# Input RMS scaling moved past the projection; gain vectors loaded as rows and transposed on the tensor engine

A Trainium2 kernel in raw Bass, reviewed for correctness before it was run.

## The reference

~~~python
import math
import jax, jax.numpy as jnp
from jax import lax
import numpy as np
D_MODEL = 1024
BATCH = 1
SEQ = 1024
DEPTH = 1
CHUNK = 64
D_MIX = D_MODEL
POOL_WIDTH = D_MIX // 2
POOL_WINDOWS = (2, 4, 8, 16)
POOL_GROUPS = len(POOL_WINDOWS)
POOL_CH = POOL_WIDTH // POOL_GROUPS
HEAD_DIM = 64
N_Q_HEADS = (D_MIX - POOL_WIDTH) // HEAD_DIM
N_KV_HEADS = 2
Q_PER_KV = N_Q_HEADS // N_KV_HEADS
WINDOW = 128
N_WIN_CHUNKS = WINDOW // CHUNK
D_FF = 4 * D_MODEL
Q_WIDTH = N_Q_HEADS * HEAD_DIM
KV_WIDTH = N_KV_HEADS * HEAD_DIM
IN_WIDTH = POOL_WIDTH + Q_WIDTH + 2 * KV_WIDTH
NORM_EPS = 1e-6
MASK_VALUE = -1e30
kernel_name = "hybrid_pool_swa_sink_alibi_trunk"
def rms_norm(x, g):
    xf = x.astype(jnp.float32)
    y = xf * lax.rsqrt(jnp.mean(xf * xf, axis=-1, keepdims=True) + NORM_EPS)
    return (y * g.astype(jnp.float32)).astype(x.dtype)
def alibi_slopes(n_heads):
    return jnp.asarray([2.0 ** (-8.0 * (h + 1) / n_heads) for h in range(n_heads)], dtype=jnp.float32)
def pool_mixer(u, pool_w, pool_scale):
    B, S, _ = u.shape
    ug = u.reshape(B, S, POOL_GROUPS, POOL_CH).astype(jnp.float32)
    cs = jnp.pad(jnp.cumsum(ug, axis=1), ((0, 0), (1, 0), (0, 0), (0, 0)))
    t = jnp.arange(S)
    outs = []
    for g, w in enumerate(POOL_WINDOWS):
        csg = cs[:, :, g]
        lo = jnp.maximum(t + 1 - w, 0)
        win_sum = csg[:, t + 1] - csg[:, lo]
        count = jnp.minimum(t + 1, w).astype(jnp.float32)[None, :, None]
        outs.append(win_sum / count - ug[:, :, g])
    pooled = jnp.stack(outs, axis=2).astype(u.dtype)
    mixed = jnp.einsum('bsgc,gcd->bsgd', pooled, pool_w)
    return mixed.reshape(B, S, POOL_WIDTH) * pool_scale
def swa_sink_attention(q, k, v, q_norm_g, k_norm_g, sinks):
    B, S = q.shape[:2]
    NC = S // CHUNK
    q = rms_norm(q, q_norm_g)
    k = rms_norm(k, k_norm_g)
    qc = q.reshape(B, NC, CHUNK, N_KV_HEADS, Q_PER_KV, HEAD_DIM)
    kc = k.reshape(B, NC, CHUNK, N_KV_HEADS, HEAD_DIM)
    vc = v.reshape(B, NC, CHUNK, N_KV_HEADS, HEAD_DIM)
    def band(xc):
        shifted = []
        for r in range(N_WIN_CHUNKS - 1, -1, -1):
            shifted.append(jnp.pad(xc, ((0, 0), (r, 0), (0, 0), (0, 0), (0, 0)))[:, :NC])
        return jnp.concatenate(shifted, axis=2)
    kb, vb = band(kc), band(vc)
    KL = N_WIN_CHUNKS * CHUNK
    s = jnp.einsum('bnikgd,bnjkd->bnkgij', qc, kb,
                   preferred_element_type=jnp.float32) * (1.0 / math.sqrt(HEAD_DIM))
    i_pos = jnp.arange(CHUNK)[:, None] + (N_WIN_CHUNKS - 1) * CHUNK
    j_pos = jnp.arange(KL)[None, :]
    dist = jnp.abs(i_pos - j_pos).astype(jnp.float32)
    slopes = alibi_slopes(N_Q_HEADS).reshape(N_KV_HEADS, Q_PER_KV)
    s = s - slopes[:, :, None, None] * dist
    key_chunk = jnp.arange(NC)[:, None] - (N_WIN_CHUNKS - 1) + jnp.arange(KL)[None, :] // CHUNK
    valid = key_chunk >= 0
    s = jnp.where(valid[None, :, None, None, None, :], s, MASK_VALUE)
    sink = sinks.astype(jnp.float32).reshape(N_KV_HEADS, Q_PER_KV)[None, None, :, :, None, None]
    m = jnp.maximum(jnp.max(s, axis=-1, keepdims=True), sink)
    p = jnp.exp(s - m)
    p = p / (jnp.sum(p, axis=-1, keepdims=True) + jnp.exp(sink - m))
    o = jnp.einsum('bnkgij,bnjkd->bnikgd', p.astype(vb.dtype), vb)
    return o.reshape(B, S, Q_WIDTH)
def setup_inputs(seed: int = 0) -> dict:
    key = jax.random.key(seed)
    ks = jax.random.split(key, 12)
    f32 = jnp.float32
    x = jax.random.normal(ks[0], (BATCH, SEQ, D_MODEL), f32)
    norm1_g = 1.0 + 0.05 * jax.random.normal(ks[1], (DEPTH, D_MODEL), f32)
    w_in = jax.random.normal(ks[2], (DEPTH, D_MODEL, IN_WIDTH), f32) * D_MODEL ** -0.5
    pool_w = jax.random.normal(ks[3], (DEPTH, POOL_GROUPS, POOL_CH, POOL_CH), f32) * POOL_CH ** -0.5
    pool_scale = 1.0 + 0.1 * jax.random.normal(ks[4], (DEPTH, POOL_WIDTH), f32)
    q_norm_g = 1.0 + 0.05 * jax.random.normal(ks[5], (DEPTH, HEAD_DIM), f32)
    k_norm_g = 1.0 + 0.05 * jax.random.normal(ks[6], (DEPTH, HEAD_DIM), f32)
    sinks = 0.5 * jax.random.normal(ks[7], (DEPTH, N_Q_HEADS), f32)
    w_out = jax.random.normal(ks[8], (DEPTH, D_MIX, D_MODEL), f32) * D_MIX ** -0.5
    norm2_g = 1.0 + 0.05 * jax.random.normal(ks[9], (DEPTH, D_MODEL), f32)
    w_up = jax.random.normal(ks[10], (DEPTH, D_MODEL, D_FF), f32) * D_MODEL ** -0.5
    w_down = jax.random.normal(ks[11], (DEPTH, D_FF, D_MODEL), f32) * D_FF ** -0.5
    return {"x": x, "norm1_g": norm1_g, "w_in": w_in, "pool_w": pool_w,
            "pool_scale": pool_scale, "q_norm_g": q_norm_g, "k_norm_g": k_norm_g,
            "sinks": sinks, "w_out": w_out, "norm2_g": norm2_g,
            "w_up": w_up, "w_down": w_down}
def reference(x, norm1_g, w_in, pool_w, pool_scale, q_norm_g, k_norm_g, sinks,
              w_out, norm2_g, w_up, w_down):
    B, S, _ = x.shape
    for l in range(DEPTH):
        h = rms_norm(x, norm1_g[l])
        proj = jnp.einsum('bsd,de->bse', h, w_in[l])
        u = proj[..., :POOL_WIDTH]
        q = proj[..., POOL_WIDTH:POOL_WIDTH + Q_WIDTH].reshape(B, S, N_Q_HEADS, HEAD_DIM)
        k = proj[..., POOL_WIDTH + Q_WIDTH:POOL_WIDTH + Q_WIDTH + KV_WIDTH].reshape(B, S, N_KV_HEADS, HEAD_DIM)
        v = proj[..., POOL_WIDTH + Q_WIDTH + KV_WIDTH:].reshape(B, S, N_KV_HEADS, HEAD_DIM)
        a = pool_mixer(u, pool_w[l], pool_scale[l])
        b = swa_sink_attention(q, k, v, q_norm_g[l], k_norm_g[l], sinks[l])
        x = x + jnp.einsum('bse,ed->bsd', jnp.concatenate([a, b], axis=-1), w_out[l])
        h2 = rms_norm(x, norm2_g[l])
        hid = jnp.square(jax.nn.relu(jnp.einsum('bsd,df->bsf', h2, w_up[l])))
        x = x + jnp.einsum('bsf,fd->bsd', hid, w_down[l])
    return x
_drawn_inputs = setup_inputs
def setup_inputs(seed=0):
    import zlib
    import numpy as np
    out = dict(_drawn_inputs(seed))
    spreads = {}
    factors = {'q_norm_g': 7.525, 'k_norm_g': 7.373, 'sinks': 8.0}
    for name, (base, spread) in spreads.items():
        noise = np.random.default_rng([zlib.crc32(name.encode()), seed]).standard_normal(out[name].shape)
        drawn = base * np.exp(spread * noise) if base else spread * noise
        out[name] = __import__('jax').numpy.asarray(drawn.astype(out[name].dtype))
    for name, factor in factors.items():
        out[name] = (out[name] * factor).astype(out[name].dtype)
    return out
~~~

## The kernel before

This version passed the check below.

Parts that the change does not touch are left out, as marked.

~~~python
import concourse.bass as bass
from concourse import mybir
from contextlib import ExitStack
F32 = mybir.dt.float32
F32R = mybir.dt.float32r
BF16 = mybir.dt.bfloat16
ALU = mybir.AluOpType
ACT = mybir.ActivationFunctionType
AX = mybir.AxisListType
P = 128
BANK = 512
HI, LO = 0, 1
def hybrid_trunk(nc, x, norm1_g, w_in, pool_w, pool_scale, q_norm_g, k_norm_g, sinks,
                 w_out, norm2_g, w_up, w_down, out):
    SEQ, D = x.shape[1], x.shape[2]
    IN_W = w_in.shape[2]
    GROUPS = pool_w.shape[1]
    POOL_W = pool_scale.shape[1]
    HD = q_norm_g.shape[1]
    NQ = sinks.shape[1]
    D_FF = w_up.shape[2]
    CHUNK = HD
    Q_W = NQ * HD
    KT = D // P
    NT = SEQ // P
    NCH = 2 * NT
    PAIRS = NQ // 2
    WINDOWS = [2 << g for g in range(GROUPS)]
    HALO = WINDOWS[-1]
    EPS = 1e-6
    MASK = -1e30
    FC = 4
    CH_FF = FC * P
    NC_FF = D_FF // CH_FF
# ... lines 35 to 42 left out
    with ExitStack() as ctx:
        def sem(name):
            return ctx.enter_context(nc.semaphore(name))
        act = ctx.enter_context(nc.sbuf_tensor("act", [P, 2, KT, SEQ], F32R))
        act_f = act[:, :, :, :].bitcast(F32)
        WGT = 2 * KT * IN_W
        wgt = ctx.enter_context(nc.sbuf_tensor("wgt", [P, WGT], F32R))
# ... lines 50 to 53 left out
        DNW = 2 * FC * BANK
# ... lines 55 to 57 left out
        UPW = 2 * KT * P
# ... lines 59 to 61 left out
        FREE = 16336
        mem = ctx.enter_context(nc.sbuf_tensor("mem", [P, FREE], F32))
        at = [0]
        def take(words):
# ... lines 66 to 68 left out
            return a
        def view(a, words):
            return mem[:, a:a + words]
        KV_W = 2 * P
        UB = HALO + P
# ... lines 74 to 86 left out
        keys_T = view(b, CHUNK + SEQ); b += CHUNK + SEQ
        q_diag = view(b, 2 * PAIRS * P).rearrange("p (c t n) -> p c t n", c=2, t=PAIRS); b += 2 * PAIRS * P
        u_T = view(b, GROUPS * UB).rearrange("p (g s) -> p g s", g=GROUPS); b += GROUPS * UB
        win_a = view(b, GROUPS * UB).rearrange("p (g s) -> p g s", g=GROUPS); b += GROUPS * UB
        win_b = view(b, 3 * UB).rearrange("p (g s) -> p g s", g=3); b += 3 * UB
        assert b <= a_B + 4 * D
        scores = [view(a_C + i * BANK, BANK).rearrange("p (t j) -> p t j", t=PAIRS) for i in range(2)]
        probs_T = [view(a_C + D + i * BANK, BANK) for i in range(2)]
        values = view(a_C + 2 * D, 8 * P).rearrange("p (r c n) -> p r c n", r=4, c=2)
        x_norm = view(a_xn, D)
        bias = view(a_bp, BANK).rearrange("p (t j) -> p t j", t=PAIRS)
        pool_map = view(a_bp + BANK, BANK).rearrange("p (g n) -> p g n", g=GROUPS)
        junk = view(a_junk, D // 2).bitcast(BF16)
        w_in_stage = ([view(a_C + i * IN_W, IN_W) for i in range(2)] + [view(a_A, IN_W)]
                      + [view(a_B + i * IN_W, IN_W) for i in range(3)])
        w_out_stage = [view(a, D) for a in (a_ws, a_ws + D, a_x, a_x + D, a_xn)]
        W_OUT_SLOT = [0, 1, 2, 3, 4, 0, 1, 4]
        dist = view(a_ws, P)
        resid = ([view(a_x + i * D, D) for i in range(2)] + [view(a_A + i * D, D) for i in range(2)]
                 + [view(a_B + i * D, D) for i in range(4)])
        norm2_row = view(a_bp, D)
        up_stage = [view(a_C + i * D, D).rearrange("p (k n) -> p k n", k=KT) for i in range(2)]
        relu_buf = [view(a_C + 2 * D + i * BANK, BANK) for i in range(2)]
        down_stage = [view(a_ws, 2 * D).rearrange("p (f n) -> p f n", f=FC),
                      view(a_xn, 2 * D).rearrange("p (f n) -> p f n", f=FC)]
        ident = view(take(P), P)
        small = lambda n: view(take(n), n)
        g1 = small(KT)
        q_gain, k_gain = small(1), small(1)
        neg_sink = small(PAIRS)
        pool_sc = small(GROUPS)
        minus_half = small(10)
        edge = small(GROUPS * HALO).rearrange("p (g j) -> p g j", g=GROUPS)
        NH = NQ + 2
        ssq, var, rinv = small(2 * NT), small(2 * NT), small(2 * NT)
        h_ssq, h_var, h_rinv = small(NH), small(NH), small(NH)
        pair = lambda: [small(PAIRS) for _ in range(2)]
        smax, neg_max, sink_gap, sink_exp, row_sum, denom, inv_den = (pair() for _ in range(7))
        bank = [ctx.enter_context(nc.psum_tensor(f"bank{i}", [P, BANK], F32)) for i in range(8)]
        KV_B, Q_B, U_B = 2, 3, 4
        XT_B = [[0, 1], [5, 6]]
        UT_B, QT_B, KT_B = 0, 1, 7
        MIX_B, SC_B, OUT_B = 0, [5, 6], [7, 1]
        TOK_B = [2, 3, 4, 0]
        Z_B = [1, 7]
        gain1_in, consts_in = sem("gain1_in"), sem("consts_in")
        x_in = [sem(f"x_in{i}") for i in range(2)]
        resid_in = [sem(f"resid_in{i}") for i in range(NT)]
        norm2_in = sem("norm2_in")
        w_in_in = [sem(f"w_in_in{i}") for i in range(6)]
        w_out_in = [sem(f"w_out_in{i}") for i in range(5)]
        up_in = [sem(f"up_in{i}") for i in range(2)]
        down_in = [sem(f"down_in{i}") for i in range(2)]
        stored = sem("stored")
        zeroed, setup_pool, setup_dve, setup_done = sem("zeroed"), sem("setup_pool"), sem("setup_dve"), sem("setup_done")
        pads_ready = sem("pads_ready")
        sumsq_ready, var_ready, rinv_ready, x_norm_ready = sem("sumsq_ready"), sem("var_ready"), sem("rinv_ready"), sem("x_norm_ready")
        xT_done, xT_hi, xT_lo = sem("xT_done"), sem("xT_hi"), sem("xT_lo")
        w_in_hi, w_in_lo = sem("w_in_hi"), sem("w_in_lo")
        rows_hi, rows_lo = sem("rows_hi"), sem("rows_lo")
        up_hi, up_lo = sem("up_hi"), sem("up_lo")
        in_done = sem("in_done")
        kv_copied, q_copied, u_copied = sem("kv_copied"), sem("q_copied"), sem("u_copied")
        squares_ready, h_ssq_ready, h_var_ready, h_rinv_ready, qk_ready = (sem(n) for n in (
            "squares_ready", "h_ssq_ready", "h_var_ready", "h_rinv_ready", "qk_ready"))
        values_ready = sem("values_ready")
        uT_done, qT_done, kT_done = sem("uT_done"), sem("qT_done"), sem("kT_done")
        halo_ready, u_T_ready, q_diag_ready, keys_ready = sem("halo_ready"), sem("u_T_ready"), sem("q_diag_ready"), sem("keys_ready")
        win_step, windows_ready, pool_step, pooled_ready = sem("win_step"), sem("windows_ready"), sem("pool_step"), sem("pooled_ready")
        mix_done, mix_hi, mix_lo = sem("mix_done"), sem("mix_hi"), sem("mix_lo")
        scores_done, biased, max_ready, negmax_ready, gap_ready = (sem(n) for n in (
            "scores_done", "biased", "max_ready", "negmax_ready", "gap_ready"))
        exp_done, denom_ready, inv_ready, probs_ready = (sem(n) for n in (
            "exp_done", "denom_ready", "inv_ready", "probs_ready"))
        pT_done, pT_copied, pv_done, att_hi, att_lo = (sem(n) for n in (
            "pT_done", "pT_copied", "pv_done", "att_hi", "att_lo"))
        tok_done, tok_added = sem("tok_done"), sem("tok_added")
        z_done, relu_done, sq_done, hid_hi, hid_lo = (sem(n) for n in (
            "z_done", "relu_done", "sq_done", "hid_hi", "hid_lo"))
        N_CONST = 7 + GROUPS
        HALF = SEQ // 2
        ORDER = [(2 * p + i, h) for p in range(FC // 2) for h in range(2) for i in range(2)]
        NZ = len(ORDER)
        NTOK = 2 * NT
        def tile(t):
            return slice(t * P, (t + 1) * P)
        block = ctx.enter_context(nc.Block())
        @block.sync
        def _(sp):
            def load_x(t):
                if t >= 2:
                    sp.wait_ge(x_norm_ready, t - 1)
                sp.dma_start(x_slot[t % 2], x_t[t]).then_inc(x_in[t % 2], 16)
            def load_w_in(k):
                if k >= 6:
                    sp.wait_ge(w_in_lo, k - 5)
                sp.dma_start(w_in_stage[k % 6], w_in_k[k]).then_inc(w_in_in[k % 6], 16)
            def load_w_out(k):
# ... lines 185 to 193 left out
                        sp.dma_start(dst[s * HD:(s + 1) * HD, :], w_out[0, r:r + HD, :]).then_inc(done, 16)
            def load_up(slot, c, f):
                sp.dma_start(up_stage[slot], w_up_k[:, :, bass.ds(c * CH_FF + f * P, P)]).then_inc(up_in[slot], 16)
            def load_down(c, dh):
                sp.dma_start(down_stage[dh], w_down_c[c, :, :, dh * BANK:(dh + 1) * BANK]).then_inc(down_in[dh], 16)
            load_x(0)
            for k in range(6):
                load_w_in(k)
            load_x(1)
            for k in range(6, KT):
                load_w_in(k)
            with nc.allow_non_contiguous_dma(reason="small per-partition gains"):
                sp.dma_start(pool_sc, pool_scale[0].rearrange("(g p) -> p g", p=P)).then_inc(consts_in, 16)
                for s in range(2):
                    half = slice(s * HD, (s + 1) * HD)
                    sp.dma_start(q_gain[half, :], q_norm_g[0].rearrange("(p a) -> p a", a=1)).then_inc(consts_in, 16)
                    sp.dma_start(k_gain[half, :], k_norm_g[0].rearrange("(p a) -> p a", a=1)).then_inc(consts_in, 16)
                    sp.dma_start(neg_sink[half, :],
                                   sinks[0:1, s * PAIRS:(s + 1) * PAIRS].to_broadcast([HD, PAIRS])).then_inc(consts_in, 16)
                for g in range(GROUPS):
                    sp.dma_start(pool_map[:, g, :], pool_w_g[:, g, :]).then_inc(consts_in, 16)
            for t in range(2, NT):
                load_x(t)
            sp.wait_ge(setup_done, 1)
            load_w_out(0)
            load_w_out(1)
            sp.wait_ge(x_norm_ready, NT - 1)
            load_w_out(2)
            sp.wait_ge(x_norm_ready, NT)
            load_w_out(3)
            sp.wait_ge(xT_done, 2 * NT)
            load_w_out(4)
            for k in range(5, KT):
                load_w_out(k)
            sp.wait_ge(rows_lo, 4)
            for t in range(2):
                sp.dma_start(resid[t], x_t[t]).then_inc(resid_in[t], 16)
# ... lines 231 to 244 left out
            def chunk(c, first=False, last=False):
                U = c * FC
# ... lines 247 to 250 left out
                if first:
                    sp.wait_ge(xT_done, 4 * NT)
                sp.wait_ge(rows_lo, c * 2 + KT - 1)
                load_down(c, 0)
# ... lines 255 to 272 left out
        def _(pool):
            nc.gpsimd.memset(ident, 0.0).then_inc(setup_pool, 1)
            nc.gpsimd.memset(minus_half, -0.5).then_inc(setup_pool, 1)
            pool.wait_ge(setup_pool, 2)
            nc.gpsimd.affine_select(out=ident, in_=ident, compare_op=ALU.not_equal, fill=1.0, base=0,
                                    pattern=[[-1, P]], channel_multiplier=1).then_inc(setup_pool, 1)
            for s in range(2):
                pool.wait_ge(setup_pool, 3 + s)
                nc.gpsimd.iota(dist[s * HD:(s + 1) * HD, :], [[-1, P]], base=CHUNK, channel_multiplier=1,
                               allow_small_or_imprecise_dtypes=True).then_inc(setup_pool, 1)
            pool.wait_ge(setup_pool, 5)
            nc.gpsimd.iota(edge, [[0, GROUPS], [1, HALO]], base=1, channel_multiplier=0,
                           allow_small_or_imprecise_dtypes=True).then_inc(setup_pool, 1)
            pool.wait_ge(setup_pool, 6)
            def inverse_rms(T):
                pool.wait_ge(sumsq_ready, T + 1)
                nc.gpsimd.tensor_scalar(out=var[:, T:T + 1], in0=ssq[:, T:T + 1], scalar1=1.0 / D, scalar2=EPS,
                                        op0=ALU.mult, op1=ALU.add).then_inc(var_ready, 1)
                pool.wait_ge(var_ready, T + 1)
                nc.gpsimd.tensor_tensor(out=rinv[:, T:T + 1], in0=var[:, T:T + 1], in1=minus_half[:, 0:1],
                                        op=ALU.pow).then_inc(rinv_ready, 1)
            def window_sums(t):
                pool.wait_ge(u_T_ready, t + 1)
# ... lines 296 to 308 left out
            def head_squares(t):
                pool.wait_ge(q_copied, t + 1)
                pool.wait_ge(kv_copied, t + 1)
                qk = qkv[:, 0:Q_W + P]
                nc.gpsimd.tensor_tensor(out=squares, in0=qk, in1=qk, op=ALU.mult).then_inc(squares_ready, 1)
            def head_inverse_rms(t):
                pool.wait_ge(h_ssq_ready, t + 1)
                nc.gpsimd.tensor_scalar(out=h_var, in0=h_ssq, scalar1=1.0 / HD, scalar2=EPS,
                                        op0=ALU.mult, op1=ALU.add).then_inc(h_var_ready, 1)
                pool.wait_ge(h_var_ready, t + 1)
                nc.gpsimd.tensor_tensor(out=h_rinv, in0=h_var, in1=minus_half, op=ALU.pow).then_inc(h_rinv_ready, 1)
# ... lines 320 to 334 left out
        def _(sc):
            def sum_squares(T, src):
                nc.scalar.activation(junk, src, ACT.Square, accum_out=ssq[:, T:T + 1]).then_inc(sumsq_ready, 1)
            def sum_squares_x(t):
                sc.wait_ge(x_in[t % 2], 16 * (t // 2 + 1))
                sum_squares(t, x_slot[t % 2])
            def sum_squares_x1(t):
                sc.wait_ge(tok_added, 2 * t + 2)
                sum_squares(NT + t, resid[t])
            def xT_high(T):
                t = T % NT
                for i in range(2):
                    sc.wait_ge(xT_done, 2 * T + i + 1)
                    src = bank[XT_B[T // NT][i]][:, :].rearrange("p (k n) -> p k n", k=4)
                    nc.scalar.activation(act[:, HI, 4 * i:4 * i + 4, tile(t)], src, ACT.Copy).then_inc(xT_hi, 1)
            def split_w_in(k):
                if k == 0:
                    sc.wait_ge(gain1_in, 16)
                sc.wait_ge(w_in_in[k % 6], 16 * (k // 6 + 1))
                nc.scalar.activation(w_in_s[:, k, HI, :], w_in_stage[k % 6], ACT.Copy,
                                     scale=g1[:, k:k + 1]).then_inc(w_in_hi, 1)
            def split_w_out(k):
                sc.wait_ge(in_done, KT * (NT - 1) + (2 * D * (k + 1) - 1) // (2 * IN_W) + 1)
                sc.wait_ge(w_out_in[W_OUT_SLOT[k]], w_out_count(k))
                nc.scalar.activation(w_out_s[:, k, HI, :], w_out_stage[W_OUT_SLOT[k]], ACT.Copy).then_inc(rows_hi, 1)
            def w_out_count(k):
                return sum(16 if j < KT // 2 else 32 for j in range(k + 1) if W_OUT_SLOT[j] == W_OUT_SLOT[k])
            def copy_in(t):
                if t >= 1:
                    sc.wait_ge(values_ready, t)
                    sc.wait_ge(uT_done, t)
                    sc.wait_ge(kT_done, t)
                sc.wait_ge(in_done, KT * (t + 1))
                nc.scalar.activation(qkv[:, Q_W:Q_W + KV_W], bank[KV_B][:, 0:KV_W], ACT.Copy).then_inc(kv_copied, 1)
                nc.scalar.activation(qkv[:, 0:Q_W].rearrange("p (t s d) -> p s t d", s=2, t=PAIRS),
                                     bank[Q_B][:, :].rearrange("p (s t d) -> p s t d", s=2, t=PAIRS),
                                     ACT.Copy).then_inc(q_copied, 1)
            def copy_u(t):
                nc.scalar.activation(u_tok, bank[U_B][:, :], ACT.Copy).then_inc(u_copied, 1)
            def evac_u(t):
                if t == 0:
                    sc.wait_ge(pads_ready, 1)
                sc.wait_ge(uT_done, t + 1)
                if t >= 1:
                    sc.wait_ge(pooled_ready, t)
                    sc.wait_ge(u_T_ready, t)
                    nc.scalar.activation(u_T[:, :, 0:HALO], u_T[:, :, P:P + HALO], ACT.Copy).then_inc(halo_ready, 1)
                    sc.wait_ge(halo_ready, t)
                nc.scalar.activation(u_T[:, :, HALO:UB], bank[UT_B][:, :].rearrange("p (g n) -> p g n", g=GROUPS),
                                     ACT.Copy).then_inc(u_T_ready, 1)
            def evac_qk(t):
                if t == 0:
# ... lines 387 to 389 left out
                for s in range(2):
                    half = slice(s * HD, (s + 1) * HD)
                    nc.scalar.activation(q_diag[half, :, :, half], src[half, :, :, :], ACT.Copy,
                                         scale=q_gain[half, :]).then_inc(q_diag_ready, 1)
                sc.wait_ge(kT_done, t + 1)
                nc.scalar.activation(keys_T[:, CHUNK + t * P:CHUNK + (t + 1) * P], bank[KT_B][:, 0:P], ACT.Copy,
                                     scale=k_gain).then_inc(keys_ready, 1)
            def evac_probs(t, cs=(0, 1)):
                for c in cs:
                    n = 2 * t + c
                    sc.wait_ge(pT_done, n + 1)
                    if t >= 1:
                        sc.wait_ge(pv_done, n - 1)
                    nc.scalar.activation(probs_T[c], bank[SC_B[c]][:, :], ACT.Copy).then_inc(pT_copied, 1)
            def mix_high(t):
                sc.wait_ge(mix_done, t + 1)
                for g in range(GROUPS):
                    nc.scalar.activation(act[:, HI, g, tile(t)], bank[MIX_B][:, g * P:(g + 1) * P], ACT.Copy,
                                         scale=pool_sc[:, g:g + 1]).then_inc(mix_hi, 1)
            def attention_high(t):
                for c in range(2):
# ... lines 411 to 414 left out
                    for s in range(2):
                        half = slice(s * HD, (s + 1) * HD)
                        nc.scalar.activation(act[half, HI, 4:8, tok], src[half, s, :, :], ACT.Copy).then_inc(att_hi, 1)
            def exponentials(t, cs=(0, 1)):
                for c in cs:
# ... lines 420 to 427 left out
            def split_up(slot, U):
                sc.wait_ge(up_in[slot], U * 8 + 16 if slot == 0 else U * 8 + 8)
                nc.scalar.activation(up_s[slot][:, HI, :, :], up_stage[slot], ACT.Copy).then_inc(up_hi, 1)
            def split_down(c, dh):
                sc.wait_ge(down_in[dh], c * 16 + 16)
                nc.scalar.activation(down_s[dh][:, HI, :, :], down_stage[dh], ACT.Copy).then_inc(rows_hi, 1)
            with nc.allow_non_contiguous_dma(reason="small per-partition gains"):
                sc.dma_start(g1, norm1_g[0].rearrange("(k p) -> p k", p=P)).then_inc(gain1_in, 16)
            sum_squares_x(0)
            split_w_in(0)
            xT_high(0)
            for k in range(1, KT):
                if k == 6:
                    sum_squares_x(1)
                split_w_in(k)
            for t in range(NT):
                if t + 1 < NT:
                    xT_high(t + 1)
                if t + 2 < NT:
                    sum_squares_x(t + 2)
                if t == NT - 1:
                    split_w_out(0)
                    split_w_out(1)
                if t >= 1:
                    evac_u(t - 1)
# ... lines 453 to 490 left out
            def chunk(c, first=False, last=False):
                for n, (f, h) in enumerate(ORDER):
                    N = c * NZ + n
# ... lines 494 to 502 left out
                    nc.scalar.activation(hid[:, f, HI, h * HALF:(h + 1) * HALF], relu_buf[n % 2],
                                         ACT.Copy).then_inc(hid_hi, 1)
                    if n in (2, 3):
                        split_up(n - 2, c * FC + n)
# ... lines 507 to 516 left out
        def _(dve):
            def xT_low(T):
                t = T % NT
                for i in range(2):
                    dve.wait_ge(xT_hi, 2 * T + i + 1)
                    src = bank[XT_B[T // NT][i]][:, :].rearrange("p (k n) -> p k n", k=4)
                    nc.vector.tensor_tensor(out=act[:, LO, 4 * i:4 * i + 4, tile(t)], in0=src,
                                            in1=act_f[:, HI, 4 * i:4 * i + 4, tile(t)],
                                            op=ALU.subtract).then_inc(xT_lo, 1)
            def normed_x(t):
                dve.wait_ge(rinv_ready, t + 1)
                if t >= 1:
                    dve.wait_ge(xT_done, 2 * t)
                nc.vector.tensor_scalar(out=x_norm, in0=x_slot[t % 2], scalar1=rinv[:, t:t + 1], scalar2=None,
                                        op0=ALU.mult).then_inc(x_norm_ready, 1)
            def normed_x1(t):
                T = NT + t
                dve.wait_ge(rinv_ready, T + 1)
                dve.wait_ge(xT_done, 2 * T)
                dve.wait_ge(tok_added, 2 * t + 2)
                if t == 0:
                    dve.wait_ge(norm2_in, 16)
                nc.vector.scalar_tensor_tensor(out=x_norm, in0=resid[t], scalar=rinv[:, T:T + 1], in1=norm2_row,
                                               op0=ALU.mult, op1=ALU.mult).then_inc(x_norm_ready, 1)
            def split_w_in(k):
                dve.wait_ge(w_in_hi, k + 1)
                nc.vector.scalar_tensor_tensor(out=w_in_s[:, k, LO, :], in0=w_in_stage[k % 6], scalar=g1[:, k:k + 1],
                                               in1=w_in_s[:, k, HI, :].bitcast(F32), op0=ALU.mult,
                                               op1=ALU.subtract).then_inc(w_in_lo, 1)
            def split_w_out(k):
                dve.wait_ge(rows_hi, k + 1)
                nc.vector.tensor_tensor(out=w_out_s[:, k, LO, :], in0=w_out_stage[W_OUT_SLOT[k]],
                                        in1=w_out_s[:, k, HI, :].bitcast(F32), op=ALU.subtract).then_inc(rows_lo, 1)
            def pooled(t):
                dve.wait_ge(win_step, 4 * t + 4)
                sums = [win_a[:, 0, :], win_b[:, 0, :], win_a[:, 2, :], win_b[:, 2, :]]
                if t == 0:
                    for g in range(GROUPS):
                        nc.vector.tensor_tensor(out=sums[g][:, HALO:2 * HALO], in0=sums[g][:, HALO:2 * HALO],
                                                in1=edge[:, g, :], op=ALU.mult).then_inc(pool_step, 1)
                    dve.wait_ge(pool_step, GROUPS)
                for g in range(GROUPS):
                    nc.vector.scalar_tensor_tensor(out=sums[g][:, HALO:UB], in0=sums[g][:, HALO:UB],
                                                   scalar=1.0 / WINDOWS[g], in1=u_T[:, g, HALO:UB],
                                                   op0=ALU.mult, op1=ALU.subtract).then_inc(
                                                       pooled_ready if g == GROUPS - 1 else pool_step, 1)
            def place_values(t):
                dve.wait_ge(kv_copied, t + 1)
                v = qkv[:, Q_W + P:Q_W + KV_W]
                nc.vector.tensor_copy(values[:, t % 4, 1, :], v)
# ... lines 567 to 571 left out
            def head_norm(t):
                dve.wait_ge(h_rinv_ready, t + 1)
                qk = qkv[:, 0:Q_W + P].rearrange("p (h d) -> p h d", d=HD)
                scale = h_rinv.rearrange("p (h a) -> p h a", a=1).to_broadcast([P, NH, HD])
                nc.vector.tensor_tensor(out=qk, in0=qk, in1=scale, op=ALU.mult).then_inc(qk_ready, 1)
            def softmax_head(t, cs=(0, 1)):
                for c in cs:
# ... lines 579 to 587 left out
                    nc.vector.scalar_tensor_tensor(out=neg_max[c], in0=smax[c], scalar=-1.0, in1=neg_sink,
                                                   op0=ALU.mult, op1=ALU.min).then_inc(negmax_ready, 1)
                    dve.wait_ge(negmax_ready, n + 1)
                    nc.vector.tensor_tensor(out=sink_gap[c], in0=neg_max[c], in1=neg_sink,
                                            op=ALU.subtract).then_inc(gap_ready, 1)
            def softmax_tail(t):
                for c in range(2):
# ... lines 595 to 601 left out
                    for pr in range(PAIRS):
                        nc.vector.tensor_scalar(out=scores[c][:, pr, :], in0=scores[c][:, pr, :],
                                                scalar1=inv_den[c][:, pr:pr + 1], scalar2=None,
                                                op0=ALU.mult).then_inc(probs_ready, 1)
            def mix_low(t):
                dve.wait_ge(mix_hi, GROUPS * (t + 1))
                for g in range(GROUPS):
                    nc.vector.scalar_tensor_tensor(out=act[:, LO, g, tile(t)], in0=bank[MIX_B][:, g * P:(g + 1) * P],
                                                   scalar=pool_sc[:, g:g + 1], in1=act_f[:, HI, g, tile(t)],
                                                   op0=ALU.mult, op1=ALU.subtract).then_inc(mix_lo, 1)
            def attention_low(t):
                for c in range(2):
# ... lines 614 to 635 left out
            def split_down(c, dh):
                dve.wait_ge(rows_hi, c * 2 + KT + dh + 1)
                nc.vector.tensor_tensor(out=down_s[dh][:, LO, :, :], in0=down_stage[dh],
                                        in1=down_s[dh][:, HI, :, :].bitcast(F32), op=ALU.subtract).then_inc(rows_lo, 1)
            dve.wait_ge(setup_pool, 6)
            steps = [0]
            def step(ins):
# ... lines 643 to 652 left out
            def window_edges():
                for g, w in enumerate(WINDOWS):
                    step(nc.vector.tensor_scalar(out=edge[:, g, :], in0=edge[:, g, :], scalar1=float(w), scalar2=None,
                                                 op0=ALU.min))
                step(nc.vector.reciprocal(edge, edge))
                for g, w in enumerate(WINDOWS):
                    step(nc.vector.tensor_scalar(out=edge[:, g, :], in0=edge[:, g, :], scalar1=float(w), scalar2=None,
                                                 op0=ALU.mult))
            normed_x(0)
            split_w_in(0)
            xT_low(0)
            for k in range(1, KT):
                if k == 6:
                    normed_x(1)
                split_w_in(k)
            xT_low(1)
            dve.wait_ge(w_in_lo, KT)
            nc.vector.memset(keys_T[:, 0:CHUNK], 0.0).then_inc(zeroed, 1)
            nc.vector.memset(q_diag, 0.0).then_inc(zeroed, 1)
            nc.vector.memset(u_T[:, :, 0:HALO], 0.0).then_inc(zeroed, 1)
# ... lines 673 to 675 left out
            dve.wait_ge(pads_ready, 1)
            dve.wait_ge(consts_in, 16 * N_CONST)
            step(nc.vector.tensor_scalar(out=q_gain, in0=q_gain, scalar1=HD ** -0.5, scalar2=None, op0=ALU.mult))
            nc.vector.tensor_scalar(out=neg_sink, in0=neg_sink, scalar1=-1.0, scalar2=None,
                                    op0=ALU.mult).then_inc(setup_done, 1)
            dve.wait_ge(setup_done, 1)
            for t in range(NT):
                if 1 <= t < NT - 1:
                    xT_low(t + 1)
                if t + 2 < NT:
                    normed_x(t + 2)
                if t == NT - 1:
                    for k in range(4):
                        split_w_out(k)
                if t >= 1:
                    pooled(t - 1)
                if t == NT - 1:
# ... lines 693 to 733 left out
            def chunk(c, first=False, last=False):
# ... lines 735 to 748 left out
                for dh in range(2):
                    for t in range(NT):
                        G = (c + 1) * NTOK + dh * NT + t
# ... lines 752 to 756 left out
            chunk(NC_FF - 1, last=True)
        @block.tensor
        def _(pe):
            def passes(out_ap, lhs, rhs, first, last):
                nc.tensor.matmul(out_ap, lhs[HI], rhs[HI], start=first, stop=False)
                nc.tensor.matmul(out_ap, lhs[HI], rhs[LO], start=False, stop=False)
                return nc.tensor.matmul(out_ap, lhs[LO], rhs[HI], start=False, stop=last)
            def transpose_x(T):
                stage = T // NT
                pe.wait_ge(x_norm_ready, T + 1)
                if T == 0:
                    pe.wait_ge(setup_pool, 6)
                if stage == 0 and T >= 3:
                    pe.wait_ge(mix_lo, GROUPS * (T - 2))
                    if T >= 4:
                        pe.wait_ge(att_lo, 4 * (T - 3))
                if stage == 0 and T == 1:
                    pe.wait_ge(xT_lo, 2)
                if stage == 1 and T > NT:
                    pe.wait_ge(xT_lo, 2 * T)
                for i in range(2):
                    for k in range(4):
                        last = nc.tensor.transpose(bank[XT_B[stage][i]][:, k * P:(k + 1) * P],
                                                   x_norm[:, (4 * i + k) * P:(4 * i + k + 1) * P], ident)
                    last.then_inc(xT_done, 1)
            def project_in(t, ks):
                lhs = lambda k: [act[:, part, k, tile(t)] for part in (HI, LO)]
                rhs = lambda k, a, n: [w_in_s[:, k, part, a:a + n] for part in (HI, LO)]
                for k in ks:
                    if k in (0, KT // 2):
                        pe.wait_ge(xT_lo, 2 * t + (1 if k == 0 else 2))
                    if t == 0:
                        pe.wait_ge(w_in_lo, k + 1)
                    first, stop = k == 0, k == KT - 1
                    if k == 0 and t >= 1:
                        pe.wait_ge(kv_copied, t)
                    passes(bank[KV_B][:, 0:KV_W], lhs(k), rhs(k, POOL_W + Q_W, KV_W), first, stop)
                    if k == 0 and t >= 1:
                        pe.wait_ge(q_copied, t)
                    passes(bank[Q_B][:, :], lhs(k), rhs(k, POOL_W, Q_W), first, stop)
                    if k == 0 and t >= 1:
                        pe.wait_ge(u_copied, t)
                    last = passes(bank[U_B][:, :], lhs(k), rhs(k, 0, POOL_W), first, stop)
                    last.then_inc(in_done, 1)
            def project_out(t, ks):
                for k in ks:
                    if k == 0:
# ... lines 804 to 806 left out
                        if t == 0:
                            pe.wait_ge(kv_copied, NT)
                            pe.wait_ge(q_copied, NT)
                        if t == 1:
                            pe.wait_ge(u_copied, NT)
                            pe.wait_ge(mix_lo, GROUPS * NT)
                        if t == NT - 1:
                            pe.wait_ge(mix_lo, GROUPS * NT)
                    if k == KT // 2:
                        pe.wait_ge(att_lo, 4 * (t + 1))
# ... lines 817 to 825 left out
            def transpose_in(t):
                pe.wait_ge(u_copied, t + 1)
                if t + 2 < NT:
                    pe.wait_ge(xT_lo, 2 * (t + 3))
                else:
                    pe.wait_ge(mix_lo, GROUPS * t)
                    pe.wait_ge(att_lo, 4 * (t - 1))
                for g in range(GROUPS):
# ... lines 834 to 839 left out
                if t >= 2:
                    pe.wait_ge(att_lo, 4 * (t - 1))
                nc.tensor.transpose(bank[KT_B][:, 0:P], qkv[:, Q_W:Q_W + P], ident).then_inc(kT_done, 1)
            def transpose_probs(t):
                for c in range(2):
# ... lines 845 to 867 left out
            def attend(t):
# ... lines 869 to 871 left out
                    pe.wait_ge(keys_ready, t + 2)
                for c in range(2):
                    n = 2 * t + c
                    pe.wait_ge(pT_copied, n + 1)
                    nc.tensor.matmul(bank[OUT_B[c]][:, :], values[:, t % 4, c, :], probs_T[c],
                                     start=True, stop=True).then_inc(pv_done, 1)
            transpose_x(0)
            for t in range(NT):
                a, b = (6, 6) if t == 0 else (2, 4 if t in (1, NT - 1) else 5)
                project_in(t, range(0, a))
                if t + 1 < NT:
                    transpose_x(t + 1)
                project_in(t, range(a, b))
                if t >= 1:
                    transpose_in(t - 1)
# ... lines 887 to 928 left out
            def down(c):
                for dh in range(2):
                    pe.wait_ge(rows_lo, c * 2 + KT + dh + 1)
                    for t in range(NT):
                        g = dh * NT + t
                        pe.wait_ge(tok_added, (c + 1) * NTOK + g - 3)
                        if t % (NT // 2) == 0 and dh == 0:
                            pe.wait_ge(hid_lo, c * NZ + (NZ - 2 if t == 0 else NZ))
                        for f in range(FC):
                            last = passes(bank[TOK_B[g % 4]][:, :], [hid[:, f, part, tile(t)] for part in (HI, LO)],
# ... lines 939 to 949 left out
_INS = ["x", "norm1_g", "w_in", "pool_w", "pool_scale", "q_norm_g", "k_norm_g", "sinks",
        "w_out", "norm2_g", "w_up", "w_down"]
def kernel(**inputs):
# ... lines 953 to 957 left out
    for name in _INS:
        a = np.ascontiguousarray(inputs[name])
        arrays[f"in_{name}"] = a
        args.append(nc.dram_tensor(f"in_{name}", a.shape, mybir.dt.from_np(a.dtype), kind="ExternalInput").ap())
    shape = arrays["in_x"].shape
    args.append(nc.dram_tensor("out_x", shape, F32, kind="ExternalOutput").ap())
# ... lines 964 to 967 left out
~~~

## The change

The per-token inverse RMS commutes with the input projection. The tensor engine therefore transposes raw x tiles straight from the load slots, and ScalarE applies `rinv` when it copies K/V, Q and U out of PSUM. This takes the `normed_x` step off VectorE and lets transposes start before the statistics exist. The norm and pool gains arrive as twelve contiguous rows, and one small transpose turns them into per-partition columns, replacing two element-wise strided loads.

~~~diff
--- before.py
+++ after.py
@@ -93,8 +93,9 @@
         scores = [view(a_C + i * BANK, BANK).rearrange("p (t j) -> p t j", t=PAIRS) for i in range(2)]
         probs_T = [view(a_C + D + i * BANK, BANK) for i in range(2)]
         values = view(a_C + 2 * D, 8 * P).rearrange("p (r c n) -> p r c n", r=4, c=2)
         x_norm = view(a_xn, D)
+        gain_rows = view(a_xn, P)[0:KT + GROUPS, :]
         bias = view(a_bp, BANK).rearrange("p (t j) -> p t j", t=PAIRS)
         pool_map = view(a_bp + BANK, BANK).rearrange("p (g n) -> p g n", g=GROUPS)
         junk = view(a_junk, D // 2).bitcast(BF16)
         w_in_stage = ([view(a_C + i * IN_W, IN_W) for i in range(2)] + [view(a_A, IN_W)]
@@ -110,12 +111,12 @@
         down_stage = [view(a_ws, 2 * D).rearrange("p (f n) -> p f n", f=FC),
                       view(a_xn, 2 * D).rearrange("p (f n) -> p f n", f=FC)]
         ident = view(take(P), P)
         small = lambda n: view(take(n), n)
-        g1 = small(KT)
+        gains = small(KT + GROUPS)
+        g1, pool_sc = gains[:, 0:KT], gains[:, KT:KT + GROUPS]
         q_gain, k_gain = small(1), small(1)
         neg_sink = small(PAIRS)
-        pool_sc = small(GROUPS)
         minus_half = small(10)
         edge = small(GROUPS * HALO).rearrange("p (g j) -> p g j", g=GROUPS)
         NH = NQ + 2
         ssq, var, rinv = small(2 * NT), small(2 * NT), small(2 * NT)
@@ -125,12 +126,13 @@
         bank = [ctx.enter_context(nc.psum_tensor(f"bank{i}", [P, BANK], F32)) for i in range(8)]
         KV_B, Q_B, U_B = 2, 3, 4
         XT_B = [[0, 1], [5, 6]]
         UT_B, QT_B, KT_B = 0, 1, 7
+        GAIN_B = 7
         MIX_B, SC_B, OUT_B = 0, [5, 6], [7, 1]
         TOK_B = [2, 3, 4, 0]
         Z_B = [1, 7]
-        gain1_in, consts_in = sem("gain1_in"), sem("consts_in")
+        gain_rows_in, consts_in = sem("gain_rows_in"), sem("consts_in")
         x_in = [sem(f"x_in{i}") for i in range(2)]
         resid_in = [sem(f"resid_in{i}") for i in range(NT)]
         norm2_in = sem("norm2_in")
         w_in_in = [sem(f"w_in_in{i}") for i in range(6)]
@@ -139,8 +141,9 @@
         down_in = [sem(f"down_in{i}") for i in range(2)]
         stored = sem("stored")
         zeroed, setup_pool, setup_dve, setup_done = sem("zeroed"), sem("setup_pool"), sem("setup_dve"), sem("setup_done")
         pads_ready = sem("pads_ready")
+        gains_done, gains_ready = sem("gains_done"), sem("gains_ready")
         sumsq_ready, var_ready, rinv_ready, x_norm_ready = sem("sumsq_ready"), sem("var_ready"), sem("rinv_ready"), sem("x_norm_ready")
         xT_done, xT_hi, xT_lo = sem("xT_done"), sem("xT_hi"), sem("xT_lo")
         w_in_hi, w_in_lo = sem("w_in_hi"), sem("w_in_lo")
         rows_hi, rows_lo = sem("rows_hi"), sem("rows_lo")
@@ -162,9 +165,9 @@
             "pT_done", "pT_copied", "pv_done", "att_hi", "att_lo"))
         tok_done, tok_added = sem("tok_done"), sem("tok_added")
         z_done, relu_done, sq_done, hid_hi, hid_lo = (sem(n) for n in (
             "z_done", "relu_done", "sq_done", "hid_hi", "hid_lo"))
-        N_CONST = 7 + GROUPS
+        N_CONST = 6 + GROUPS
         HALF = SEQ // 2
         ORDER = [(2 * p + i, h) for p in range(FC // 2) for h in range(2) for i in range(2)]
         NZ = len(ORDER)
         NTOK = 2 * NT
@@ -174,9 +177,10 @@
         @block.sync
         def _(sp):
             def load_x(t):
                 if t >= 2:
-                    sp.wait_ge(x_norm_ready, t - 1)
+                    sp.wait_ge(xT_done, 2 * (t - 1))
+                    sp.wait_ge(sumsq_ready, t - 1)
                 sp.dma_start(x_slot[t % 2], x_t[t]).then_inc(x_in[t % 2], 16)
             def load_w_in(k):
                 if k >= 6:
                     sp.wait_ge(w_in_lo, k - 5)
@@ -196,15 +200,12 @@
                 sp.dma_start(up_stage[slot], w_up_k[:, :, bass.ds(c * CH_FF + f * P, P)]).then_inc(up_in[slot], 16)
             def load_down(c, dh):
                 sp.dma_start(down_stage[dh], w_down_c[c, :, :, dh * BANK:(dh + 1) * BANK]).then_inc(down_in[dh], 16)
             load_x(0)
-            for k in range(6):
+            for k in range(KT):
                 load_w_in(k)
             load_x(1)
-            for k in range(6, KT):
-                load_w_in(k)
             with nc.allow_non_contiguous_dma(reason="small per-partition gains"):
-                sp.dma_start(pool_sc, pool_scale[0].rearrange("(g p) -> p g", p=P)).then_inc(consts_in, 16)
                 for s in range(2):
                     half = slice(s * HD, (s + 1) * HD)
                     sp.dma_start(q_gain[half, :], q_norm_g[0].rearrange("(p a) -> p a", a=1)).then_inc(consts_in, 16)
                     sp.dma_start(k_gain[half, :], k_norm_g[0].rearrange("(p a) -> p a", a=1)).then_inc(consts_in, 16)
@@ -216,13 +217,15 @@
                 load_x(t)
             sp.wait_ge(setup_done, 1)
             load_w_out(0)
             load_w_out(1)
-            sp.wait_ge(x_norm_ready, NT - 1)
+            sp.wait_ge(xT_done, 2 * (NT - 1))
+            sp.wait_ge(sumsq_ready, NT - 1)
             load_w_out(2)
-            sp.wait_ge(x_norm_ready, NT)
+            sp.wait_ge(xT_done, 2 * NT)
+            sp.wait_ge(sumsq_ready, NT)
             load_w_out(3)
-            sp.wait_ge(xT_done, 2 * NT)
+            sp.wait_ge(gains_done, 1)
             load_w_out(4)
             for k in range(5, KT):
                 load_w_out(k)
             sp.wait_ge(rows_lo, 4)
@@ -348,9 +351,9 @@
                     src = bank[XT_B[T // NT][i]][:, :].rearrange("p (k n) -> p k n", k=4)
                     nc.scalar.activation(act[:, HI, 4 * i:4 * i + 4, tile(t)], src, ACT.Copy).then_inc(xT_hi, 1)
             def split_w_in(k):
                 if k == 0:
-                    sc.wait_ge(gain1_in, 16)
+                    sc.wait_ge(gains_ready, 1)
                 sc.wait_ge(w_in_in[k % 6], 16 * (k // 6 + 1))
                 nc.scalar.activation(w_in_s[:, k, HI, :], w_in_stage[k % 6], ACT.Copy,
                                      scale=g1[:, k:k + 1]).then_inc(w_in_hi, 1)
             def split_w_out(k):
@@ -364,14 +367,16 @@
                     sc.wait_ge(values_ready, t)
                     sc.wait_ge(uT_done, t)
                     sc.wait_ge(kT_done, t)
                 sc.wait_ge(in_done, KT * (t + 1))
-                nc.scalar.activation(qkv[:, Q_W:Q_W + KV_W], bank[KV_B][:, 0:KV_W], ACT.Copy).then_inc(kv_copied, 1)
+                sc.wait_ge(rinv_ready, t + 1)
+                nc.scalar.activation(qkv[:, Q_W:Q_W + KV_W], bank[KV_B][:, 0:KV_W], ACT.Copy,
+                                     scale=rinv[:, t:t + 1]).then_inc(kv_copied, 1)
                 nc.scalar.activation(qkv[:, 0:Q_W].rearrange("p (t s d) -> p s t d", s=2, t=PAIRS),
                                      bank[Q_B][:, :].rearrange("p (s t d) -> p s t d", s=2, t=PAIRS),
-                                     ACT.Copy).then_inc(q_copied, 1)
+                                     ACT.Copy, scale=rinv[:, t:t + 1]).then_inc(q_copied, 1)
             def copy_u(t):
-                nc.scalar.activation(u_tok, bank[U_B][:, :], ACT.Copy).then_inc(u_copied, 1)
+                nc.scalar.activation(u_tok, bank[U_B][:, :], ACT.Copy, scale=rinv[:, t:t + 1]).then_inc(u_copied, 1)
             def evac_u(t):
                 if t == 0:
                     sc.wait_ge(pads_ready, 1)
                 sc.wait_ge(uT_done, t + 1)
@@ -430,20 +435,23 @@
                 nc.scalar.activation(up_s[slot][:, HI, :, :], up_stage[slot], ACT.Copy).then_inc(up_hi, 1)
             def split_down(c, dh):
                 sc.wait_ge(down_in[dh], c * 16 + 16)
                 nc.scalar.activation(down_s[dh][:, HI, :, :], down_stage[dh], ACT.Copy).then_inc(rows_hi, 1)
-            with nc.allow_non_contiguous_dma(reason="small per-partition gains"):
-                sc.dma_start(g1, norm1_g[0].rearrange("(k p) -> p k", p=P)).then_inc(gain1_in, 16)
-            sum_squares_x(0)
-            split_w_in(0)
+            sc.dma_start(gain_rows[0:KT, :], norm1_g[0].rearrange("(k p) -> k p", p=P)).then_inc(gain_rows_in, 16)
+            sc.dma_start(gain_rows[KT:KT + GROUPS, :],
+                         pool_scale[0].rearrange("(g p) -> g p", p=P)).then_inc(gain_rows_in, 16)
+            sc.wait_ge(gains_done, 1)
+            nc.scalar.activation(gains, bank[GAIN_B][:, 0:KT + GROUPS], ACT.Copy).then_inc(gains_ready, 1)
             xT_high(0)
-            for k in range(1, KT):
-                if k == 6:
-                    sum_squares_x(1)
+            for k in range(KT):
+                if k == 4:
+                    sum_squares_x(0)
                 split_w_in(k)
             for t in range(NT):
                 if t + 1 < NT:
                     xT_high(t + 1)
+                if t == 0:
+                    sum_squares_x(1)
                 if t + 2 < NT:
                     sum_squares_x(t + 2)
                 if t == NT - 1:
                     split_w_out(0)
@@ -522,14 +530,8 @@
                     src = bank[XT_B[T // NT][i]][:, :].rearrange("p (k n) -> p k n", k=4)
                     nc.vector.tensor_tensor(out=act[:, LO, 4 * i:4 * i + 4, tile(t)], in0=src,
                                             in1=act_f[:, HI, 4 * i:4 * i + 4, tile(t)],
                                             op=ALU.subtract).then_inc(xT_lo, 1)
-            def normed_x(t):
-                dve.wait_ge(rinv_ready, t + 1)
-                if t >= 1:
-                    dve.wait_ge(xT_done, 2 * t)
-                nc.vector.tensor_scalar(out=x_norm, in0=x_slot[t % 2], scalar1=rinv[:, t:t + 1], scalar2=None,
-                                        op0=ALU.mult).then_inc(x_norm_ready, 1)
             def normed_x1(t):
                 T = NT + t
                 dve.wait_ge(rinv_ready, T + 1)
                 dve.wait_ge(xT_done, 2 * T)
@@ -538,8 +540,10 @@
                     dve.wait_ge(norm2_in, 16)
                 nc.vector.scalar_tensor_tensor(out=x_norm, in0=resid[t], scalar=rinv[:, T:T + 1], in1=norm2_row,
                                                op0=ALU.mult, op1=ALU.mult).then_inc(x_norm_ready, 1)
             def split_w_in(k):
+                if k == 0:
+                    dve.wait_ge(gains_ready, 1)
                 dve.wait_ge(w_in_hi, k + 1)
                 nc.vector.scalar_tensor_tensor(out=w_in_s[:, k, LO, :], in0=w_in_stage[k % 6], scalar=g1[:, k:k + 1],
                                                in1=w_in_s[:, k, HI, :].bitcast(F32), op0=ALU.mult,
                                                op1=ALU.subtract).then_inc(w_in_lo, 1)
@@ -657,14 +661,10 @@
                 step(nc.vector.reciprocal(edge, edge))
                 for g, w in enumerate(WINDOWS):
                     step(nc.vector.tensor_scalar(out=edge[:, g, :], in0=edge[:, g, :], scalar1=float(w), scalar2=None,
                                                  op0=ALU.mult))
-            normed_x(0)
-            split_w_in(0)
             xT_low(0)
-            for k in range(1, KT):
-                if k == 6:
-                    normed_x(1)
+            for k in range(KT):
                 split_w_in(k)
             xT_low(1)
             dve.wait_ge(w_in_lo, KT)
             nc.vector.memset(keys_T[:, 0:CHUNK], 0.0).then_inc(zeroed, 1)
@@ -681,10 +681,8 @@
             dve.wait_ge(setup_done, 1)
             for t in range(NT):
                 if 1 <= t < NT - 1:
                     xT_low(t + 1)
-                if t + 2 < NT:
-                    normed_x(t + 2)
                 if t == NT - 1:
                     for k in range(4):
                         split_w_out(k)
                 if t >= 1:
@@ -762,11 +760,13 @@
                 nc.tensor.matmul(out_ap, lhs[HI], rhs[LO], start=False, stop=False)
                 return nc.tensor.matmul(out_ap, lhs[LO], rhs[HI], start=False, stop=last)
             def transpose_x(T):
                 stage = T // NT
-                pe.wait_ge(x_norm_ready, T + 1)
-                if T == 0:
-                    pe.wait_ge(setup_pool, 6)
+                src = x_slot[T % 2] if stage == 0 else x_norm
+                if stage == 0:
+                    pe.wait_ge(x_in[T % 2], 16 * (T // 2 + 1))
+                else:
+                    pe.wait_ge(x_norm_ready, T - NT + 1)
                 if stage == 0 and T >= 3:
                     pe.wait_ge(mix_lo, GROUPS * (T - 2))
                     if T >= 4:
                         pe.wait_ge(att_lo, 4 * (T - 3))
@@ -776,9 +776,9 @@
                     pe.wait_ge(xT_lo, 2 * T)
                 for i in range(2):
                     for k in range(4):
                         last = nc.tensor.transpose(bank[XT_B[stage][i]][:, k * P:(k + 1) * P],
-                                                   x_norm[:, (4 * i + k) * P:(4 * i + k + 1) * P], ident)
+                                                   src[:, (4 * i + k) * P:(4 * i + k + 1) * P], ident)
                     last.then_inc(xT_done, 1)
             def project_in(t, ks):
                 lhs = lambda k: [act[:, part, k, tile(t)] for part in (HI, LO)]
                 rhs = lambda k, a, n: [w_in_s[:, k, part, a:a + n] for part in (HI, LO)]
@@ -874,11 +874,15 @@
                     n = 2 * t + c
                     pe.wait_ge(pT_copied, n + 1)
                     nc.tensor.matmul(bank[OUT_B[c]][:, :], values[:, t % 4, c, :], probs_T[c],
                                      start=True, stop=True).then_inc(pv_done, 1)
+            pe.wait_ge(gain_rows_in, 32)
+            pe.wait_ge(setup_pool, 6)
+            nc.tensor.transpose(bank[GAIN_B][:, 0:KT + GROUPS], gain_rows,
+                                ident[0:KT + GROUPS, 0:KT + GROUPS]).then_inc(gains_done, 1)
             transpose_x(0)
             for t in range(NT):
-                a, b = (6, 6) if t == 0 else (2, 4 if t in (1, NT - 1) else 5)
+                a, b = (7, 7) if t == 0 else (2, 4 if t in (1, NT - 1) else 5)
                 project_in(t, range(0, a))
                 if t + 1 < NT:
                     transpose_x(t + 1)
                 project_in(t, range(a, b))
~~~

## The check

The check is the build for the chip, then a run in the instruction-level simulator with its race detector on. The run must end, and the outputs must be finite and agree with the reference within bounds. The ways it can end:

A. it passes
B. a data race: two accesses to the same memory (SBUF, PSUM or DRAM) that nothing orders, a PSUM bank conflict among them
C. a semaphore race: a wait that different increments can meet, or an increment or clear that is not ordered with a wait and can change what the wait sees
D. deadlock or hang: instructions wait on each other for ever, whether the build finds the cycle, the simulator stops, or the run times out
E. NaN or inf turns up in an output or on the way
F. wrong values: finite, but they differ from the reference by more than the check allows
G. a read of memory that was never written or still holds another tile's data, or an access out of bounds
H. the build refuses the kernel: no space, an operand or instruction that the hardware rules do not allow, or a check of the builder such as low-precision accumulation
I. the chip stops the program with an error

## The review, before the run

**Gain path: safe.**
- Two DMAs add 32 to `gain_rows_in`, and PE waits for 32 and for `setup_pool` 6 (identity complete).
- The shapes agree: [12,128] in, `ident[0:12, 0:12]`, [128,12] out.
- ScalarE copies after `gains_done`. Both `split_w_in(0)` versions wait for `gains_ready`, and this also covers `pool_sc` later.
- Bank 7 is next written by `transpose_in(0)`, behind `u_copied` 1, which follows the gains copy on ScalarE.
- `gain_rows` lies in `x_norm`, unused until stage 1. `load_w_out(4)` waits for `gains_done`.
- `consts_in`: six small loads plus four `pool_map` loads make 10 = `N_CONST`.

**x slots: safe.**
- `load_x(t)` overwrites tile t-2. `xT_done >= 2*(t-1)` and `sumsq_ready >= t-1` cover both readers.
- `load_w_out(2)` and `load_w_out(3)` wait for 14/7 and 16/8, which cover tiles 6 and 7.
- No later load can bump `x_in` before PE and ScalarE pass their waits.

**Counts and deadlock.**
- `x_norm_ready` now counts stage 1 only, and PE waits for `T - NT + 1`.
- At the start, SP needs `w_in_lo` 2 before `load_x(1)`. VectorE reaches that after tile 0 alone.
- PE runs k=0..6, then `transpose_x(1)`, then k=7. `xT_low(1)` follows all eight weight splits. No cycle is visible.

**Numerics: safe.** Row scaling commutes with the projection. `copy_in` waits for `rinv_ready` t+1, and the high/low split is scale-free.

**Transpose banks 0 and 1: least trusted.** Each stage-0 `transpose_x(T)` overwrites both banks, which ScalarE (`xT_high(T-1)`) and VectorE (`xT_low(T-1)`) read for the previous tile.
- T=1 has an explicit `pe.wait_ge(xT_lo, 2)`.
- T>=3 waits for `mix_lo` `GROUPS*(T-2)`. That increment comes from `mix_low(T-3)`, which follows `xT_low(T-1)` in VectorE order.
- T=2 has neither. Formerly `x_norm_ready >= 3` covered it, since `normed_x(2)` came after `xT_low(1)` on VectorE. The new wait, `x_in[0] >= 32`, shows only that the load landed. That load was gated by `xT_done` 2 and `sumsq_ready` 1, and neither involves `xT_low(1)`.

The remaining PE waits before `transpose_x(2)` are these:
- At t=1, a=2, so `project_in(1, range(0, 2))` meets k=0 only and waits for `xT_lo` 2*1+1 = 3. That releases bank 0. The wait for 4 sits at k=4, after the transpose.
- `kv_copied`, `q_copied` and `u_copied` 1 come from ScalarE. They follow `xT_high(1)`, so ScalarE's read is ordered. ScalarE's visible t=0 waits (`xT_done`, `x_in`, `in_done` 8, `rinv_ready` 1) imply nothing about VectorE beyond `w_in_lo` 8.
- `w_in_lo` 8 precedes `xT_low(1)` in VectorE order.
- `pads_ready`, which does follow `xT_low(1)`, is first waited for in `evac_u(0)`. That comes after `xT_high(2)`, so it is too late.

So the i=1 half of `xT_low(1)`, which reads bank 1 and raises `xT_lo` to 4, is unordered with the i=1 transposes of tile 2 writing bank 1. In practice VectorE is probably finished long before, so values would likely agree. The race detector should still find a missing order. The Trainium skill's PSUM page says that a PE write and a VectorE access to one bank and quadrant are not arbitrated and raise a collision error. The cure is `pe.wait_ge(xT_lo, 4)` before `transpose_x(2)`, most simply by waiting for `2 * T` at T=1 and T=2.

The omitted lines could hide an order, but at t=0 PE should have only the rest of `project_in(0)` left there.

A 0.09, B 0.81, C 0.02, D 0.03, E 0.01, F 0.01, G 0.01, H 0.02, I 0.00

Forecast: B

## The result

The version failed with a data race.

~~~text
RaceCondition: Single-core race (core 0)
WRITE(mem) without proper synchronization with prior op WRITE(mem) which is Activation instruction #17, but this WRITE is only synchronized with Activation instructions through #13.
Prior Instruction I-490 : ACT Activation wait:S[x_in1]>=16 out=[dt.bfloat16@mem_set+30720:[[32672, 128], [1, 1024]], dt.float32@mem_set+16093:[[16336, 128], [1, 1]]] in=[dt.float32@mem_set+1024:[[16336, 128], [1, 1024]], 0, 1, 0] func=ActivationFunctionType.Square  update:S[sumsq_ready]++1
Current Instruction I-492 : ACT Activation wait:S[x_in0]>=32 out=[dt.bfloat16@mem_set+30720:[[32672, 128], [1, 1024]], dt.float32@mem_set+16094:[[16336, 128], [1, 1]]] in=[dt.float32@mem_set:[[16336, 128], [1, 1024]], 0, 1, 0] func=ActivationFunctionType.Square  update:S[sumsq_ready]++1
~~~

## The repair

A later version passed the same check. Against the failing version:

~~~diff
--- before.py
+++ after.py
@@ -331,18 +331,20 @@
                     head_squares(t)
                     head_inverse_rms(t)
                 else:
                     inverse_rms(t)
             for T in range(NT + 2, 2 * NT):
                 inverse_rms(T)
         @block.scalar
         def _(sc):
             def sum_squares(T, src):
+                if T >= 1:
+                    sc.wait_ge(sumsq_ready, T)
                 nc.scalar.activation(junk, src, ACT.Square, accum_out=ssq[:, T:T + 1]).then_inc(sumsq_ready, 1)
             def sum_squares_x(t):
                 sc.wait_ge(x_in[t % 2], 16 * (t // 2 + 1))
                 sum_squares(t, x_slot[t % 2])
             def sum_squares_x1(t):
                 sc.wait_ge(tok_added, 2 * t + 2)
                 sum_squares(NT + t, resid[t])
             def xT_high(T):
                 t = T % NT
@@ -764,21 +766,19 @@
                 src = x_slot[T % 2] if stage == 0 else x_norm
                 if stage == 0:
                     pe.wait_ge(x_in[T % 2], 16 * (T // 2 + 1))
                 else:
                     pe.wait_ge(x_norm_ready, T - NT + 1)
                 if stage == 0 and T >= 3:
                     pe.wait_ge(mix_lo, GROUPS * (T - 2))
                     if T >= 4:
                         pe.wait_ge(att_lo, 4 * (T - 3))
-                if stage == 0 and T == 1:
-                    pe.wait_ge(xT_lo, 2)
-                if stage == 1 and T > NT:
+                if T >= 1:
                     pe.wait_ge(xT_lo, 2 * T)
                 for i in range(2):
                     for k in range(4):
                         last = nc.tensor.transpose(bank[XT_B[stage][i]][:, k * P:(k + 1) * P],
                                                    src[:, (4 * i + k) * P:(4 * i + k + 1) * P], ident)
                     last.then_inc(xT_done, 1)
             def project_in(t, ks):
                 lhs = lambda k: [act[:, part, k, tile(t)] for part in (HI, LO)]
                 rhs = lambda k, a, n: [w_in_s[:, k, part, a:a + n] for part in (HI, LO)]
~~~

## Which parts matter

Each of these was run through the same check:

- only the part of the repair at lines 340 to 340 (from `nc.scalar.activation(junk, src, ACT.Square, accum_out=ssq[:, T:T + 1])`) of the failing version: failed with a data race ("PsumBankConflict: PSUM bank conflict (core 0): PE WRITE(bank1) and the earlier DVE READ(bank1) both use PSUM bank 1, partitions 0-31, and nothing orders them: the earlier instruction is DVE instruction #21 and engine PE is only synchronized with DVE instructions through #20. Two engines may not access one 2048-byte PSUM bank within the same 32-partition quadrant at the same time, reads included and whether or not their bytes overlap (here partitions 0-127 on DVE and 0-127 on PE): the bank is one single-ported RAM per partition and the hardware does not a")
- only the part of the repair at lines 773 to 775 (from `if stage == 0 and T == 1:`) of the failing version: failed with a data race, as before

## Why

The failing pair is two `ACT.Square` activations on ScalarE that write the same scratch, `junk` (bf16 offset 30720 in both instructions). The prior one waits for `x_in1>=16` and puts its sum at 16093. The current one waits for `x_in0>=32` and puts its sum at 16094. They are `sum_squares_x(1)` and `sum_squares_x(2)`, which the change makes neighbours at t=0:

`if t == 0: sum_squares_x(1)`
`if t + 2 < NT: sum_squares_x(t + 2)`

Here the detector wants a semaphore path although both instructions run on one engine.

**The order before.** `sum_squares_x(1)` ran before `split_w_in(6)`. `sum_squares_x(2)` ran after `xT_high(1)`, which waits for `xT_done` 4. That needed `transpose_x(1)`, hence `x_norm_ready` 2, `rinv_ready` 2 and `sumsq_ready` 2. The deleted `normed_x` chain therefore also told ScalarE that its own earlier Square had finished.

**The order after.** PE transposes raw x behind `x_in`, so here `xT_done` 4 says nothing of the statistics of tile 1. The current Square's own wait, `x_in0>=32`, comes from `load_x(2)`, which waited for `sumsq_ready` 1. That is one short, since it covers tile 0 only.

**The numbers.** Suppose the two `sc.dma_start` calls count.
- The gains copy is #3, and `xT_high(0)` is #4 and #5.
- `split_w_in(0..3)` are #6 to #9, `sum_squares_x(0)` is #10, and `split_w_in(4..7)` are #11 to #14.
- `xT_high(1)` is #15 and #16, and `sum_squares_x(1)` is #17.

This gives the tool's #17. Its #13 is then `split_w_in(6)`. PE ran `project_in(0, range(0, 7))` before `transpose_x(1)`, and so had waited for `w_in_lo` 7, which follows `w_in_hi` 7. The numbering rule is inferred, but both numbers fit.

**The repair.** `if T >= 1: sc.wait_ge(sumsq_ready, T)` makes each Square wait for the previous one to finish. In the printed lines only the Squares raise `sumsq_ready`, and up to T=7 they run in order of T, so this is a real order and cures the reported race.

It is not sufficient. Run alone, it failed with a `PsumBankConflict` on bank 1, a PE write against a DVE read. The second part, `if T >= 1: pe.wait_ge(xT_lo, 2 * T)`, removes that. `transpose_x(2)` had lost the order that `x_norm_ready` 3 gave against `xT_low(1)`. Of `xT_lo`, `project_in(1, range(0, 2))` waits for no more than 3, which releases bank 0 and not bank 1. The second part alone failed as before, so the two races are independent and both parts are needed.

Within the second part, T=1 and T>NT keep the waits they had. For T=3 to 7 the `mix_lo` wait appears to give the order already, and T=NT uses banks 5 and 6. None of these was run apart.

**Not settled.**
- DVE #21 cannot be counted out, because lines before and after `xT_low(1)` are left out. Assigning it to `xT_low(1)` rests on the code and on the pattern "through #20".
- Whether later Squares also raced is not shown. Their load waits are one short in the same way, but left-out lines may order them.

## On a chip

The reported pair probably does no harm: no printed line reads `junk`, the two sums go to different columns, and the Trainium skill's page "TensorE: Matmul & The Clock Gate" calls the ScalarE queue strict FIFO. The bank 1 conflict behind it is a real hazard, because the skill's page "PSUM — Partial Sum Buffer" says that such an overlap raises an error and can corrupt the read. Whether the two accesses would actually coincide in time is not shown.

## The review in hindsight

The letter was right, and the race it named is real. The run with only the Square wait added failed on bank 1, PE write against DVE read, as the review had described. Its place was not the first failure, though, and its cure alone does not pass: the run with only the `xT_lo` part failed as before.

The miss is an omission beside "`xT_done >= 2*(t-1)` and `sumsq_ready >= t-1` cover both readers." That sentence is right about the x slots as inputs. Another operand of the same activation, the shared output `junk`, was never listed as a buffer, and no order between ScalarE's own writes was checked.

The code showed it. `sum_squares` writes one `junk` for every T, and the change puts `sum_squares_x(1)` and `sum_squares_x(2)` next to each other at t=0. The review had already traced what dropping the stage-0 `x_norm_ready` waits removed for PE against VectorE. The same trace back through `rinv_ready` and `sumsq_ready` to ScalarE itself could have found this pair.

## What to carry to other kernels

When a change deletes a step in a semaphore chain, list every pair which that chain ordered, including an engine's own earlier writes, and find a new path for each. Scratch outputs that nobody reads count too: the detector here rejected two unordered writes to one by the same engine. A tool that stops at the first race can hide a second one, so a single repair may only uncover the next, as the partial runs show.
